# A change to a kernel

A Trainium2 kernel in raw Bass for eight cores. Each change is traced through the code before it is run; then its result is given, and at the end why.

## The inputs

From the reference program:

~~~python
D_MODEL = 2048
BATCH = 4
SEQ = 4096
DEPTH = 1
MIX_WIDTH = D_MODEL
POOL_WIDTH = MIX_WIDTH // 2
LRU_WIDTH = MIX_WIDTH - POOL_WIDTH
POOL_WINDOWS = (2, 4, 8, 16)
N_POOL_GROUPS = len(POOL_WINDOWS)
POOL_GROUP = POOL_WIDTH // N_POOL_GROUPS
LRU_HEADS = 8
LRU_HEAD_DIM = LRU_WIDTH // LRU_HEADS
CONV_WIDTH = 4
LRU_C = 8.0
N_MEM = 256
XATTN_HEADS = 4
XATTN_HEAD_DIM = D_MODEL // XATTN_HEADS
D_FF = 4 * D_MODEL
LN_EPS = 1e-5
DEEPNORM_ALPHA = (2.0 * DEPTH) ** 0.25
DEEPNORM_BETA = (8.0 * DEPTH) ** -0.25
def setup_inputs(seed: int = 0) -> dict:
    key = jax.random.key(seed)
    ks = jax.random.split(key, 32)
    f32 = jnp.float32
    def nrm(k, shape, scale):
        return jax.random.normal(k, shape, f32) * scale
    L = DEPTH
    u = jax.random.uniform(ks[10], (L, LRU_WIDTH), f32, 0.9, 0.999)
    s = u ** (1.0 / LRU_C)
    lam = jnp.log(s) - jnp.log1p(-s)
    return {
        "x": nrm(ks[0], (BATCH, SEQ, D_MODEL), 1.0),
        "mem": nrm(ks[1], (BATCH, N_MEM, D_MODEL), 1.0),
        "w_in": nrm(ks[2], (L, D_MODEL, POOL_WIDTH + 2 * LRU_WIDTH), D_MODEL ** -0.5),
        "conv_w": nrm(ks[3], (L, CONV_WIDTH, LRU_WIDTH), CONV_WIDTH ** -0.5),
        "conv_b": nrm(ks[4], (L, LRU_WIDTH), 0.01),
        "w_a": nrm(ks[5], (L, LRU_HEADS, LRU_HEAD_DIM, LRU_HEAD_DIM), LRU_HEAD_DIM ** -0.5),
        "b_a": nrm(ks[6], (L, LRU_HEADS, LRU_HEAD_DIM), 0.01),
        "w_x": nrm(ks[7], (L, LRU_HEADS, LRU_HEAD_DIM, LRU_HEAD_DIM), LRU_HEAD_DIM ** -0.5),
        "b_x": nrm(ks[8], (L, LRU_HEADS, LRU_HEAD_DIM), 0.01),
        "lru_lambda": lam,
        "w_pool": nrm(ks[11], (L, N_POOL_GROUPS, POOL_GROUP, POOL_GROUP), POOL_GROUP ** -0.5),
        "b_pool": nrm(ks[12], (L, N_POOL_GROUPS, POOL_GROUP), 0.01),
        "pool_scale": 1.0 + nrm(ks[13], (L, POOL_WIDTH), 0.1),
        "w_out": nrm(ks[14], (L, MIX_WIDTH, D_MODEL), MIX_WIDTH ** -0.5 * DEEPNORM_BETA),
        "ln1_g": 1.0 + nrm(ks[15], (L, D_MODEL), 0.05),
        "ln1_b": nrm(ks[16], (L, D_MODEL), 0.01),
        "w_q": nrm(ks[17], (L, D_MODEL, D_MODEL), D_MODEL ** -0.5),
        "w_k": nrm(ks[18], (L, D_MODEL, D_MODEL), D_MODEL ** -0.5),
        "w_v": nrm(ks[19], (L, D_MODEL, D_MODEL), D_MODEL ** -0.5 * DEEPNORM_BETA),
        "w_o": nrm(ks[20], (L, D_MODEL, D_MODEL), D_MODEL ** -0.5 * DEEPNORM_BETA),
        "ln2_g": 1.0 + nrm(ks[21], (L, D_MODEL), 0.05),
        "ln2_b": nrm(ks[22], (L, D_MODEL), 0.01),
        "w_ff1": nrm(ks[23], (L, D_MODEL, D_FF), D_MODEL ** -0.5 * DEEPNORM_BETA),
        "w_ff2": nrm(ks[24], (L, D_FF, D_MODEL), D_FF ** -0.5 * DEEPNORM_BETA),
        "ln3_g": 1.0 + nrm(ks[25], (L, D_MODEL), 0.05),
        "ln3_b": nrm(ks[26], (L, D_MODEL), 0.01),
    }
~~~

## The kernel

This version passes the check below. Parts that the changes do not touch are left out, as marked.

~~~python
import contextlib
import numpy as np
import concourse.bass as bass
import concourse.mybir as mybir
from concourse.bass_utils import run_bass_kernel_spmd
F32 = mybir.dt.float32
BF16 = mybir.dt.bfloat16
ALU = mybir.AluOpType
AF = mybir.ActivationFunctionType
D = 2048
SEQ = 4096
NB = 4
NCORE = 8
TOK = 2048
T = 1024
NPASS = 2
KC = 16
ALPHA = 2.0 ** 0.25
LN_EPS = 1e-5
NPP = 256
BW = 256
NSLOT = 6
NPRE = 16
C_CONVW, C_CONVB, C_BA, C_BX, C_LAM, C_BPOOL, C_PSCALE = 0, 32, 40, 48, 56, 64, 72
C_LN = 80
C_FLAG, C_OMF, C_RC = 176, 177, 178
P_CH, P_C, P_HBA, P_HBX, P_BPS, P_E, P_L = 0, 8, 16, 24, 32, 40, 48
P_SC = 512.0 ** -0.5
U_OFF, XC_OFF, THA_OFF, A_OFF, THI_OFF, UP_OFF, Q_OFF, R_OFF = 0, 3120, 6192, 8240, 10288, 12336, 14416, 15456
PORD = (3, 2, 1, 0)
JORD = (6, 7, 4, 5, 2, 3, 0, 1)
NSTG = 6
def head(p, i):
    if p:
        return i
    return i % 8 if i < 16 else JORD[i - 16]
def bigs(p, r):
    if not 0 <= r < 8:
        return []
    if p:
        return [("pool", r // 2, r % 2)]
    if r % 2 == 0:
        return [("gate", r, 0), ("gate", r + 1, 0)]
    return [("pool", r // 2, 0), ("pool", r // 2, 1)]
def plin_block(p, r):
    return {3: 0, 5: 1, 7: 2, 8: 3}.get(r) if p else {2: 0, 4: 1, 6: 2, 8: 3}.get(r)
def pd_u(p, i):
    return 0 if p or i < 16 else 3 * (3 * (i - 16) % 2)
def pd_big(p, r, h):
    return 3 if p else 3 * ((3 * r + 1 + h) % 2)
def pd_gx(p, i):
    return 2 if p or i >= 15 else 3
def kv_tasks(p, step):
    if p or not 2 <= step <= 22:
        return []
    return [step - 2] if step < 12 else [10 + 2 * (step - 12), 11 + 2 * (step - 12)]
def kv_units(t):
    h, i = divmod(t, 8)
    return 24 * h + (0, 2, 4, 8, 12, 14, 16, 20)[i]
def kv_groups(p, step):
    return [(t, u) for t in kv_tasks(p, step) for u in range(2 + 2 * (t % 4 // 2))]
def kv_store(t, u):
    h, i = divmod(t, 8)
    return 16 * h + (0, 0, 0, 4, 0, 0, 8, 12)[i] + u
# ... lines 65 to 67 left out
        for step in range(-2, 24 - 16 * p):
# ... lines 69 to 77 left out
def halves(li):
    if li == 0:
        return [(h, c) for c in range(4) for h in range(2)] + [(h, c) for h in range(2) for c in range(4, KC)]
    if li == 1:
        return [(h, c) for h in range(2) for c in range(KC)]
    return ([(0, c) for c in range(12)] + [(1, c) for c in range(4)] + [(0, c) for c in range(12, KC)]
            + [(1, c) for c in range(4, KC)])
HSEQ = [halves(li) for li in range(3)]
HLAST = [[max(n for n, (h2, c) in enumerate(HSEQ[li]) if h2 == h) for h in range(2)] for li in range(3)]
HFIRST = [[min(n for n, (h2, c) in enumerate(HSEQ[li]) if h2 == h) for h in range(2)] for li in range(3)]
def z_no(p, li, n):
    return 96 * p + 32 * li + n
def n_no(p, li, h, c):
    return 96 * p + 32 * li + 16 * h + c
def x_no(p, li, h, c):
    return 64 * p + 32 * li + 16 * h + c
def r_no(p, li, n):
    return 144 * p + (0, 32, 64)[li] + n
def f_no(p, r, n):
    return 76 * p + (0, 28, 44, 60)[r] + n
# ... lines 98 to 113 left out
    for step in range(-2, 24):
# ... lines 115 to 129 left out
        for li, name in ((0, "out"), (1, ""), (2, "f2")):
# ... lines 131 to 152 left out
    for first, last, name in sorted(uses):
# ... lines 154 to 159 left out
    def __init__(self, handle):
        self.h = handle
        self.n = 0
    def up(self, ins):
        ins.then_inc(self.h, 1)
        self.n += 1
        return self.n
def build_nc():
    nc = bass.Bass("TRN2", target_bir_lowering=False)
    def dram(name, shape, kind="ExternalInput"):
        return nc.dram_tensor(name, list(shape), F32, kind=kind).ap()
    xT = dram("xT", [D, TOK])
# ... lines 172 to 187 left out
    ms = nc.dram_tensor("ms", [4, 128, 4, 1024], BF16, kind="Internal").ap()
    ns = nc.dram_tensor("ns", [4, 128, 8, 512], BF16, kind="Internal").ap()
    outT = dram("outT", [D, TOK], kind="ExternalOutput")
    es = contextlib.ExitStack()
    with es:
        def sb(name, shape, dt):
            return es.enter_context(nc.sbuf_tensor(name, list(shape), dt))
        xf = sb("xf", [128, KC * T + 128], F32)
        xb = sb("xb", [128, KC, T], BF16)
# ... lines 197 to 204 left out
        ones = sb("ones", [128, 128], BF16)
# ... lines 206 to 209 left out
        G = [sb(f"G{i}", [128, T], F32) for i in range(4)]
        Bq = [sb(f"B{i}", [128, T], BF16) for i in range(2)]
        xhb = sb("xhb", [128, KC * 16], BF16)
        xhf = xhb.bitcast(F32)
        PD = [es.enter_context(nc.psum_tensor(f"pd{i}", [128, T], F32)) for i in range(4)]
        GB = [g.bitcast(BF16) for g in G]
        PB = [b.bitcast(BF16) for b in PD]
        xfB = xf.bitcast(BF16)
        PS = psum_buffers()
        SB = small_banks()
        RING = ring_plan()
        def sem(name):
            return es.enter_context(nc.semaphore(name))
        l_ring = [sem(f"l_ring{i}") for i in range(NSLOT)]
        l_pp, l_ws, l_mem, l_xh, l_x1 = (sem(n) for n in ("l_pp", "l_ws", "l_mem", "l_xh", "l_x1"))
        l_px = [[sem(f"l_px{i}_{q}") for q in range(4)] for i in range(3)]
# ... lines 226 to 231 left out
        m_out, m_stat, m_s, m_t, m_o, m_f1, m_f2 = (
            sem(n) for n in ("m_out", "m_stat", "m_s", "m_t", "m_o", "m_f1", "m_f2"))
        a_init, a_u, a_conv, a_bq, a_ta, a_ti, a_exp, a_exp2, a_mult = (
            sem(n) for n in ("a_init", "a_u", "a_conv", "a_bq", "a_ta", "a_ti", "a_exp", "a_exp2", "a_mult"))
        a_gate, a_halo, a_up, a_py, a_e, a_pt, a_relu = (
            sem(n) for n in ("a_gate", "a_halo", "a_up", "a_py", "a_e", "a_pt", "a_relu"))
        a_z2, a_std, a_x, a_xb, a_log = (sem(n) for n in ("a_z2", "a_std", "a_x", "a_xb", "a_log"))
        d_ones, d_par, d_uc, d_conv, d_cu, d_rst, d_y = (
            sem(n) for n in ("d_ones", "d_par", "d_uc", "d_conv", "d_cu", "d_rst", "d_y"))
        d_mix, d_cp, d_res, d_zb, d_var, d_norm, d_sq, d_kv, d_nb, d_p = (
            sem(n) for n in ("d_mix", "d_cp", "d_res", "d_zb", "d_var", "d_norm", "d_sq", "d_kv", "d_nb", "d_p"))
        d_step = Steps(sem("d_step"))
        def xfc(c):
            return xf[:, c * T:(c + 1) * T]
        def sv(off, i, width, lo, n):
            b = off + i * width
            return xf[:, b + lo:b + lo + n]
        def s_u(i, lo, n):
            return sv(U_OFF, i, 1040, lo, n)
        def s_up(i, lo, n):
            return sv(UP_OFF, i, 1040, lo, n)
        def s_xc(i):
            return sv(XC_OFF, i, 1024, 0, T)
        def s_tha(i, n=T):
            return sv(THA_OFF, i, 1024, 0, n)
        def s_a(i):
            return sv(A_OFF, i, 1024, 0, T)
        def s_thi(i):
            return sv(THI_OFF, i, 1024, 0, T)
        def s_qr(st, lo, n):
            return sv(Q_OFF if st % 2 == 0 else R_OFF, 0, 1040, lo, n)
        def memv(k):
            return GB[k // 8][:, (k % 8) * 256:(k % 8) * 256 + 256]
        def small(w, i, lo=0, n=4):
            return xhf[:, 32 * w + 4 * i + lo:32 * w + 4 * i + lo + n]
        def kvt(d, lo, n):
            return GB[2][:, d * 256 + lo:d * 256 + lo + n]
        def stg(n):
            i = n % NSTG
            return GB[2][:, 1024 + i * 512:1536 + i * 512] if i < 2 else GB[3][:, i * 512 - 1024:i * 512 - 512]
        def half(b, lo, n):
            return PD[1][:, 512 * b + lo:512 * b + lo + n]
        def bank(k):
            return PD[k // 2][:, (k % 2) * 512:(k % 2 + 1) * 512]
        def xfh(h, c):
            return xf[:, c * T + h * 512:c * T + h * 512 + 512]
        def xbh(h, c):
            return xb[:, c, h * 512:(h + 1) * 512]
        def gh(i, h):
            return G[i][:, h * 512:(h + 1) * 512]
        def zq(n):
            return Bq[n % 4 // 2][:, (n % 2) * 512:(n % 2 + 1) * 512]
        def zb(li, n):
            if li < 2:
                return xbh(*HSEQ[li][n])
            return GB[3][:, (n % 4) * 512:(n % 4 + 1) * 512]
        def col(t, c):
            return t[:, c:c + 1]
        def chain(p):
            return (24, 0, 16) if p == 0 else (8, 24, 0)
        def tensor_program(e):
            ps_free = {}
            def block(*name):
                s, n = RING[name]
                e.wait_ge(l_ring[s], 16 * n)
                return s
            def ready_bank(*banks):
                for k in banks:
                    if k in ps_free and (k == banks[0] or ps_free[k] != ps_free.get(banks[0])):
                        e.wait_ge(*ps_free[k])
            def ready(b):
                ready_bank(2 * b, 2 * b + 1)
            def release(b, sem, n):
                ps_free[2 * b] = ps_free[2 * b + 1] = (sem, n)
            def release_bank(k, sem, n):
                ps_free[k] = (sem, n)
            def take(key):
                b = PS[key]
                ready(b)
                return b
            def take_half(key):
                ready_bank(2 + SB[key])
                return SB[key]
            def proj_part(b, s, off, src, q):
                for k in range(4 * q, 4 * q + 4):
                    for tt in range(2):
                        ins = e.matmul(PD[b][:, tt * 512:(tt + 1) * 512], lhsT=ring[:, s, k * BW + off:k * BW + off + 128],
                                       rhs=src[:, k, tt * 512:(tt + 1) * 512], start=(k == 0), stop=(k == KC - 1))
                return ins
            def proj(b, s, off, src, done=None, n0=0, skip=0, between=None):
                for k in range(KC):
                    if done is not None:
                        e.wait_ge(done, n0 + skip + k + 1)
                    if between is not None:
                        between(k)
                    for tt in range(2):
                        ins = e.matmul(PD[b][:, tt * 512:(tt + 1) * 512], lhsT=ring[:, s, k * BW + off:k * BW + off + 128],
                                       rhs=src[:, k, tt * 512:(tt + 1) * 512], start=(k == 0), stop=(k == KC - 1))
                return ins
            def proj4(p, order, chunk):
# ... lines 332 to 346 left out
                for n in range(8):
                    release_bank(n, d_res, r_no(p, 0, n) + 1)
            def proj_half(k0, s, off, src, h, due=None, n0=0, between=None):
                ready_bank(k0)
                for k in range(KC):
                    if due is not None:
                        e.wait_ge(due, n0 + k + 1)
                    if between is not None:
                        between(k)
                    ins = e.matmul(bank(k0), lhsT=ring[:, s, k * BW + off:k * BW + off + 128],
                                   rhs=src[:, k, h * 512:(h + 1) * 512], start=(k == 0), stop=(k == KC - 1))
                return ins
            def stat(p, li, n):
                h, c = HSEQ[li][n]
                if n == HFIRST[li][h]:
                    ready_bank(4 + 2 * h, 5 + 2 * h)
                first, last = n == HFIRST[li][h], n == HLAST[li][h]
                e.wait_ge(d_zb, z_no(p, li, n) + 1)
                e.matmul(bank(4 + 2 * h), lhsT=ones[:], rhs=zb(li, n), start=first, stop=last)
                e.wait_ge(a_z2, z_no(p, li, n) + 1)
                e.matmul(bank(5 + 2 * h), lhsT=ones[:], rhs=zq(n), start=first, stop=last).then_inc(m_stat, 1)
                if last:
                    for k in (4 + 2 * h, 5 + 2 * h):
                        release_bank(k, d_var, 6 * p + 2 * li + h + 1)
            def kv_group(t, u):
                h, i = divmod(t, 8)
                s = block("kv", t)
# ... lines 374 to 381 left out
                elif i < 4:
                    e.wait_ge(d_kv, kv_units(8 * h) + 4)
                    for r in range(2):
                        for d in range(4):
# ... lines 386 to 388 left out
                else:
                    e.wait_ge(d_kv, kv_units(8 * h + 4) + 4)
                    for d in range(4):
                        o = d * 1024 + (u % 2) * 512
# ... lines 393 to 396 left out
            def halo(g, n):
                s = block("P", 0, n)
                b = take_half(("halo", n))
                if n == 0:
                    e.wait_ge(l_xh, 16)
                for h in range(2):
                    for k in range(KC):
                        o = k * BW + h * 128
                        ins = e.matmul(half(b, 16 * h, 16), lhsT=ring[:, s, o:o + 128], rhs=xhb[:, k * 16:(k + 1) * 16],
                                       start=(k == 0), stop=(k == KC - 1))
                ins.then_inc(m_halo, 1)
                release_bank(2 + b, a_halo, n + 1)
            def pool_linear(p, n, q):
                g = PORD[n]
                tt, h = divmod(q, 2)
                if p == 0 and n == 0 and q == 0:
                    e.wait_ge(l_ws, 48)
                e.wait_ge(d_mix, 8 * p + 2 * n + 2)
                b = take_half(("plin", p, n, q))
                for k in range(2):
                    ins = e.matmul(half(b, 0, 512), lhsT=wp[:, g, k, h * 128:(h + 1) * 128],
                                   rhs=tb[:, 2 * g + k, tt * 512:(tt + 1) * 512], start=(k == 0), stop=(k == 1))
                ins.then_inc(m_plin, 1)
                release_bank(2 + b, a_py, 16 * p + 4 * n + q + 1)
            def lru_gate(wt, b, i, j, done, freed):
                ready(b)
                for tt in range(2):
                    ins = e.matmul(PD[b][:, tt * 512:(tt + 1) * 512], lhsT=wt[:, j, :],
                                   rhs=Bq[i % 2][:, tt * 512:(tt + 1) * 512], start=True, stop=True)
                ins.then_inc(done, 1)
                release(b, freed, i + 1)
# ... lines 428 to 482 left out
                    if not groups:
                        for t, u in kv[4:]:
                            kv_group(t, u)
                        if lin is not None:
                            for q in range(4):
                                pool_linear(p, lin, q)
            def behind(p, li, n0, n1):
                due = list(range(n0, n1))
                def between(k):
                    if due and k % 4 == 3:
                        stat(p, li, due.pop(0))
                return between
            def out_groups(p, li, start, name, src, done, late):
                due = 0
                for n in range(start, 32):
                    h, c = HSEQ[li][n]
                    s = block(name, p, c // 2 + 24 * (li == 2))
                    if late is not None and n == 0:
                        ins = proj_half(n % 4, s, 0, src, h, *late)
                    else:
                        ins = proj_half(n % 4, s, (c % 2) * 128, src, h)
                    ins.then_inc(done, 1)
                    release_bank(n % 4, d_res, r_no(p, li, n + 48 * (li == 2)) + 1)
                    for _ in range(2):
                        if due <= n - 2:
                            stat(p, li, due)
                            due += 1
            def attention(p, h, behind_li, n0, n1):
                sm = [block("M", p, q) for q in range(4)]
                between = behind(p, behind_li, n0, n1)
                def turn(i):
                    k0 = 4 + 2 * h + i % 2
                    e.wait_ge(d_p, 8 * p + i + 1)
                    ready_bank(k0)
                    for c in range(8):
                        ins = e.transpose(out=PB[k0 // 2][:, (k0 % 2) * T + c * 128:(k0 % 2) * T + (c + 1) * 128],
                                          in_=tb[:, 8 + i % 4, c * 128:(c + 1) * 128], identity=idn[:])
                    ins.then_inc(m_t, 1)
                    release_bank(k0, a_pt, 8 * p + i + 1)
                for i in range(4 * h, 4 * h + 4):
                    b = i % 2
                    ready(b)
                    for k in range(KC):
                        if i % 4 == 0:
                            e.wait_ge(a_xb, x_no(p, 0, h, k) + 1)
                            between(k)
                        if i % 4 and k == 13:
                            turn(i - 1)
                        for hf in range(2):
                            o = (k % 4) * 1024 + hf * 512
                            ins = e.matmul(bank(2 * b + hf), lhsT=xb[:, k, i * 128:(i + 1) * 128],
                                           rhs=ring[:, sm[k // 4], o:o + 512], start=(k == 0), stop=(k == KC - 1))
                    ins.then_inc(m_s, 1)
                    release(b, a_e, 32 * p + 4 * i + 4)
                def weigh(s, c, lo, n):
                    for k in range(8):
                        o = k * 512 + (c % 4) * 128
                        ins = e.matmul(bank(c % 4)[:, lo:lo + n], lhsT=ring[:, s, o:o + 128],
                                       rhs=tb[:, k, h * 512 + lo:h * 512 + lo + n], start=(k == 0), stop=(k == 7))
                    return ins
                s = block("N", p, h, 0)
                e.wait_ge(a_pt, 8 * p + 4 * h + 3)
                for c in range(4):
                    ready_bank(c)
                    if c == 3:
                        turn(4 * h + 3)
                    weigh(s, c, 0, 384)
                e.wait_ge(a_pt, 8 * p + 4 * h + 4)
                due = 16 * h
                for c in range(KC):
                    if c < 4:
                        ins = weigh(s, c, 384, 128)
                    else:
                        if c % 4 == 0:
                            s = block("N", p, h, c // 4)
                        ready_bank(c % 4)
                        ins = weigh(s, c, 0, 512)
                    ins.then_inc(m_o, 1)
                    release_bank(c % 4, d_res, r_no(p, 1, 16 * h + c) + 1)
                    for _ in range(2):
                        if c >= 4 and due <= 16 * h + c - 3:
                            stat(p, 1, due)
                            due += 1
            for p in range(NPASS):
                if p:
                    between = behind(0, 2, 30, 32)
                    for j in range(8):
                        if j == 0:
                            e.wait_ge(l_x1, 64)
                        s = block("G", p, j // 2)
                        b = take(("gate", p, j))
                        proj(b, s, (j % 2) * 128, xb, between=between if j == 0 else None).then_inc(m_gate, 1)
                        release(b, a_gate, 8 * p + j + 1)
                lru(p)
                def mixed(k):
                    if k < 8:
                        e.wait_ge(a_py, 16 * p + 4 * (3 - k // 2) + 4)
                    else:
                        e.wait_ge(d_y, NPRE + 8 * p + (JORD.index(k - 8) if p == 0 else k - 8) + 1)
                ys = [8 + head(p, i) for i in range(24 - 16 * p - 8, 24 - 16 * p)]
                proj4(p, [6, 7, 4, 5, 2, 3] + ys[:6] + [0, 1] + ys[6:], mixed)
                out_groups(p, 0, 8, "out", tb, m_out, None)
                if p == 0:
                    e.wait_ge(l_id, 16)
                attention(p, 0, 0, 30, 32)
                attention(p, 1, 1, 13, 16)
                between = behind(p, 1, 29, 32)
                for n in range(24):
                    h, j = divmod(n, 12)
                    s = block("f1", p, j // 2)
                    ins = proj_half(n % 4, s, (j % 2) * 128, xb, h, a_xb if j == 0 else None, x_no(p, 1, h, 0),
                                    between if n == 0 else None)
                    ins.then_inc(m_f1, 1)
                    release_bank(n % 4, a_relu, f_no(p, 0, n) + 1)
                for r in range(4):
                    for j in range(0 if r else 12, KC):
                        n = f_no(p, r, j if r else j + 12)
                        s = block("f1", p, 8 * r + j // 2)
                        b = take(("f1", p, r, j))
                        proj(b, s, (j % 2) * 128, xb).then_inc(m_f1, 1)
                        release(b, a_relu, n + 1)
                    if r == 3:
# ... lines 605 to 609 left out
                            ins = proj(b, s, (c % 2) * 128, tb)
                        else:
                            ins = proj(b, s, 0, tb, d_sq, f_no(p, r, 0), 12 if r == 0 else 0)
                        ins.then_inc(m_f2, 1)
                        release(b, d_res, r_no(p, 2, 16 * r + c) + 1)
                out_groups(p, 2, 0, "f2", tb, m_f2, (d_sq, f_no(p, 3, 0)))
            for n in range(30, 32):
                stat(1, 2, n)
        def scalar_program(e):
            def pool_out(p, n, q):
                g = PORD[n]
                tt, h = divmod(q, 2)
                oc = 2 * g + h
                e.wait_ge(m_plin, 16 * p + 4 * n + 2 * tt + 2)
                e.activation(out=tb[:, oc, tt * 512:(tt + 1) * 512], in_=half(SB["plin", p, n, q], 0, 512),
                             func=AF.Identity, bias=col(dp, P_BPS + oc), scale=col(pp, C_PSCALE + oc)).then_inc(a_py, 1)
            def big_out(p, r, h):
                groups = bigs(p, r)
# ... lines 628 to 631 left out
                if kind == "gate":
                    e.wait_ge(m_gate, 8 * p + a + 1)
                    e.activation(out=tb[:, 8 + JORD[a], :], in_=src, func=AF.Gelu_apprx_tanh).then_inc(a_gate, 1)
                else:
                    e.wait_ge(m_pool, 8 * p + 2 * a + c + 1)
                    if a:
                        e.wait_ge(d_mix, 8 * p + 2 * (a - 1) + c + 1)
                    e.activation(out=s_up(c, 16, T), in_=src, func=AF.Copy).then_inc(a_up, 1)
            def lru(p):
                n, base, off = chain(p)
                for step in range(-2, n):
# ... lines 643 to 688 left out
                    if 0 <= step + 1 < n:
                        i, k = base + step + 1, (step + 1) % 3
                        e.wait_ge(d_conv, i + 1)
                        if i >= 2:
                            e.wait_ge(m_gx, i - 1)
                        e.activation(out=Bq[i % 2][:], in_=s_xc(k), func=AF.Copy).then_inc(a_bq, 1)
                    if lin is not None and not early:
                        for q in range(4):
                            pool_out(p, lin, q)
                    big_out(p, ahead, 1)
                    if step + 2 < n:
                        i, k = base + step + 2, (step + 2) % 3
                        e.wait_ge(m_u, i + 1)
                        if i >= 3:
                            e.wait_ge(d_cu, i - 2)
                        if p == 1 and step == -2:
                            e.wait_ge(st_out, 32 * KC)
                        e.activation(out=s_u(k, 16, T), in_=PD[pd_u(p, step + 2)][:, :], func=AF.Copy).then_inc(a_u, 1)
            def square(p, li, n):
                h, c = HSEQ[li][n]
                e.wait_ge(d_res, r_no(p, li, n + 48 * (li == 2)) + 1)
                if n >= 4 or li:
                    e.wait_ge(m_stat, z_no(p, li, n) - 3 if n >= 4 else z_no(p, li, 0))
                else:
                    e.wait_ge(m_gx, NPRE + 8 * p + 8)
                e.activation(out=zq(n), in_=xfh(h, c), func=AF.Square).then_inc(a_z2, 1)
            def deviation(p, li, h):
                i = 6 * p + 2 * li + h + 1
                e.wait_ge(d_var, i)
                e.activation(out=gh(1, h), in_=gh(1, h), func=AF.Ln, bias=LN_EPS).then_inc(a_log, 1)
                e.wait_ge(a_log, i)
                e.activation(out=gh(1, h), in_=gh(1, h), func=AF.Exp, scale=-0.5).then_inc(a_std, 1)
            def scale(p, li, h, c0, c1):
                cg = C_LN + 32 * li
                for c in range(c0, c1):
                    e.wait_ge(d_norm, n_no(p, li, h, c) + 1)
                    e.activation(out=xfh(h, c), in_=gh(2, c % 2), func=AF.Identity, bias=col(pp, cg + 16 + c),
                                 scale=col(pp, cg + c)).then_inc(a_x, 1)
                    if li < 2:
                        e.activation(out=xbh(h, c), in_=gh(2, c % 2), func=AF.Identity, bias=col(pp, cg + 16 + c),
                                     scale=col(pp, cg + c)).then_inc(a_xb, 1)
            def squares(p, li):
                for n in range(32):
                    square(p, li, n)
                    if n == HLAST[li][0] + 2:
                        deviation(p, li, 0)
                    elif n > HLAST[li][0] + 2 and n <= HLAST[li][0] + 10:
                        c = 2 * (n - HLAST[li][0] - 3)
                        scale(p, li, 0, c, c + 2)
            def attention(p, h, li, lh):
                def expo(i):
                    e.wait_ge(d_nb, 8 * p + i + 1)
                    if i >= 4:
                        e.wait_ge(m_t, 8 * p + i - 3)
                    for hd in range(4):
                        ins = e.activation(out=tb[:, 8 + i % 4, hd * 256:(hd + 1) * 256],
                                           in_=PD[i % 2][:, hd * 256:(hd + 1) * 256], func=AF.Exp, scale=P_SC,
                                           bias=small(1, i, hd, 1), accum_out=small(2, i, hd, 1))
                        ins.then_inc(a_e, 1)
                def turned(i):
                    k0 = 4 + 2 * h + i % 2
                    e.wait_ge(m_t, 8 * p + i + 1)
                    e.activation(out=tb[:, 0:8, i * 128:(i + 1) * 128],
                                 in_=PB[k0 // 2][:, (k0 % 2) * T:(k0 % 2 + 1) * T].rearrange("p (c t) -> p c t", t=128),
                                 func=AF.Copy).then_inc(a_pt, 1)
                i0 = 4 * h
                deviation(p, li, lh)
                scale(p, li, lh, 0, 2)
                for i in range(3):
                    expo(i0 + i)
                    scale(p, li, lh, 3 * i + 2, 3 * i + 4)
                    turned(i0 + i)
                    scale(p, li, lh, 3 * i + 4, 3 * i + 5)
                expo(i0 + 3)
                scale(p, li, lh, 11, 12)
                turned(i0 + 3)
                for c in range(KC):
                    square(p, 1, 16 * h + c)
                    if c < 4:
                        scale(p, li, lh, 12 + c, 13 + c)
            def relu(n, b, out):
                e.wait_ge(m_f1, n + 1)
                if n % 76 >= 2:
                    e.wait_ge(d_sq, n - 1)
                e.activation(out=out, in_=b, func=AF.Relu).then_inc(a_relu, 1)
# ... lines 774 to 803 left out
        def vector_program(e):
            def after(n):
                e.wait_ge(d_step.h, n)
# ... lines 807 to 939 left out
            def residual(x, done, m, src, a, w):
                e.wait_ge(done, m)
                if w is not None:
                    e.wait_ge(*w)
                if a:
                    ins = e.scalar_tensor_tensor(out=x, in0=x, scalar=ALPHA, in1=src, op0=ALU.mult, op1=ALU.add)
                else:
                    ins = e.tensor_tensor(out=x, in0=x, in1=src, op=ALU.add)
                ins.then_inc(d_res, 1)
            def cast(p, li, n):
                h, c = HSEQ[li][n]
                e.wait_ge(d_res, r_no(p, li, n + 48 * (li == 2)) + 1)
                if li == 2 and n >= 4:
                    e.wait_ge(m_stat, z_no(p, li, n) - 3)
                e.tensor_copy(out=zb(li, n), in_=xfh(h, c)).then_inc(d_zb, 1)
            def moments(p, li, h):
                if p == 0 and li == 0 and h == 0:
                    for i in range(NSTG):
                        e.wait_ge(st_kv[i], 16 * len(range(i, 64, NSTG)))
                e.wait_ge(m_stat, z_no(p, li, HLAST[li][h]) + 1)
                after(d_step.up(e.tensor_scalar(out=gh(0, h), in0=bank(4 + 2 * h), scalar1=1.0 / D, scalar2=None,
                                                op0=ALU.mult)))
                after(d_step.up(e.tensor_tensor(out=gh(1, h), in0=gh(0, h), in1=gh(0, h), op=ALU.mult)))
                e.scalar_tensor_tensor(out=gh(1, h), in0=bank(5 + 2 * h), scalar=1.0 / D, in1=gh(1, h),
                                       op0=ALU.mult, op1=ALU.subtract).then_inc(d_var, 1)
            def shift(p, li, h):
                e.wait_ge(a_std, 6 * p + 2 * li + h + 1)
                after(d_step.up(e.scalar_tensor_tensor(out=gh(0, h), in0=gh(0, h), scalar=-1.0, in1=gh(1, h),
                                                       op0=ALU.mult, op1=ALU.mult)))
            def normal(p, li, h, c0, c1):
                for c in range(c0, c1):
                    t = gh(2, c % 2)
                    if li < 2 and x_no(0, li, h, c) >= 2:
                        e.wait_ge(a_xb, x_no(p, li, h, c) - 1)
                    elif li < 2 and p:
                        e.wait_ge(a_x, 96 * p)
                    elif li == 2 and 16 * h + c >= 2:
                        e.wait_ge(a_x, n_no(p, li, h, c) - 1)
                    elif li == 2:
                        e.wait_ge(a_xb, 64 * (p + 1))
                    after(d_step.up(e.tensor_tensor(out=t, in0=xfh(h, c), in1=gh(1, h), op=ALU.mult)))
                    e.tensor_tensor(out=t, in0=t, in1=gh(0, h), op=ALU.add).then_inc(d_norm, 1)
            def residuals(p, li):
                for n in range(32):
                    h, c = HSEQ[li][n]
                    if li == 0:
                        src = bank(n if n < 8 else n % 4)
                        residual(xfh(h, c), m_out, 32 * p + n + 1, src, True, (l_xf[c], 16 * (p + 1)))
                    else:
                        residual(xfh(h, c), m_f2, 80 * p + 48 + n + 1, bank(n % 4), False, None)
                    cast(p, li, n)
                    if n == HLAST[li][0] + 2:
                        moments(p, li, 0)
                    elif n > HLAST[li][0] + 2 and n <= HLAST[li][0] + 10:
                        c = 2 * (n - HLAST[li][0] - 3)
                        if c == 0:
                            shift(p, li, 0)
                        normal(p, li, 0, c, c + 2)
            def attention(p, h, li, lh):
                def maxima(i):
                    e.wait_ge(m_s, 8 * p + i + 1)
                    after(d_step.up(e.tensor_reduce(out=small(0, i), in_=PD[i % 2][:, :].rearrange("p (h m) -> p h m", m=256),
                                                    axis=mybir.AxisListType.X, op=ALU.max, negate=True)))
                    e.tensor_scalar(out=small(1, i), in0=small(0, i), scalar1=P_SC, scalar2=None,
                                    op0=ALU.mult).then_inc(d_nb, 1)
                def normalise(i):
                    e.wait_ge(a_e, 32 * p + 4 * i + 4)
                    after(d_step.up(e.reciprocal(out=small(3, i), in_=small(2, i))))
                    for hd in range(4):
                        pt = tb[:, 8 + i % 4, hd * 256:(hd + 1) * 256]
                        ins = e.tensor_scalar(out=pt, in0=pt, scalar1=small(3, i, hd, 1), scalar2=None, op0=ALU.mult)
                    ins.then_inc(d_p, 1)
                i0 = 4 * h
                moments(p, li, lh)
                shift(p, li, lh)
                normal(p, li, lh, 0, 2)
                for i in range(4):
                    maxima(i0 + i)
                    normal(p, li, lh, 3 * i + 2, 3 * i + 3)
                    normalise(i0 + i)
                    if i < 3:
                        normal(p, li, lh, 3 * i + 3, 3 * i + 5)
                for c in range(KC):
                    n = 16 * h + c
                    residual(xfh(h, c), m_o, 32 * p + n + 1, bank(c % 4), True, (a_x, n_no(p, 0, h, c) + 1))
                    cast(p, 1, n)
                    if c < 4:
                        normal(p, li, lh, 12 + c, 13 + c)
            def squared(n, out, src):
                e.wait_ge(a_relu, n + 1)
                e.tensor_tensor(out=out, in0=src, in1=src, op=ALU.mult).then_inc(d_sq, 1)
            e.memset(ones[:], 1.0).then_inc(d_ones, 1)
            e.memset(car_h[:], 0.0).then_inc(d_ones, 1)
            e.memset(car_u[:], 0.0).then_inc(d_ones, 1)
            e.wait_ge(a_init, 2)
# ... lines 1035 to 1072 left out
        def gpsimd_program(e):
            used = {}
            def load(name, src, done, n):
                s = RING[name][0]
                if s in used:
                    e.wait_ge(*used[s])
                e.dma_start(out=ring[:, s], in_=src).then_inc(l_ring[s], 16)
                used[s] = (done, n)
            def load_part(dst, src, t0, q, done):
                e.dma_start(out=dst[:, 4 * q:4 * q + 4, :], in_=src[512 * q:512 * q + 512, t0:t0 + T].rearrange(
                    "(k p) t -> p k t", p=128)).then_inc(done, 16)
            def load_kv(t):
                h, i = divmod(t, 8)
                load(("kv", t), (w_k, w_q, w_v, w_o)[i // 2][2 * h + i % 2], m_kv, kv_units(t + 1))
            load_part(xb, xpT, 0, 0, l_px[0][0])
            for step in range(-2, 23):
# ... lines 1089 to 1115 left out
                    load_part(tb, xpT, T, step - 3, l_px[1][step - 3])
                if step == 7:
                    e.dma_start(out=wp[:], in_=w_pool.rearrange("g (k p) n -> p g k n", p=128)).then_inc(l_ws, 16)
                    e.dma_start(out=idn[:], in_=ident[:, :]).then_inc(l_id, 16)
                    e.dma_start(out=xhb[:, :].rearrange("p (k t) -> p k t", t=16),
                                in_=xhT.rearrange("(k p) t -> p k t", p=128)).then_inc(l_xh, 16)
                if 8 <= step < 12:
                    if step == 8:
                        e.wait_ge(m_u, 8)
                    load_part(xb, xT, 0, step - 8, l_px[2][step - 8])
            for p in range(NPASS):
                if p:
                    for b in range(4):
                        load(("G", p, b), w_in[8 + b], m_gate, 8 * p + 2 * b + 2)
                    for b in range(4):
                        load(("L", p, b), w_in[4 + b], m_u, 24 + 2 * b + 2)
# ... lines 1132 to 1153 left out
        def sync_program(e):
            def store_kv(t, u):
                h, i = divmod(t, 8)
                n = kv_store(t, u)
                e.wait_ge(d_kv, kv_units(t) + u + 1)
                if i < 4:
                    k = 2 * u % 4
                    dst = ms[2 * (t % 2) + u // 2, :, k:k + 2, h * 256:(h + 1) * 256]
                    src = stg(n).rearrange("p (k m) -> p k m", m=256)
                else:
                    dst = ns[2 * (t % 2) + u % 2, :, 2 * h + u // 2, :]
                    src = stg(n)
                e.dma_start(out=dst, in_=src).then_inc(st_kv[n % NSTG], 16)
# ... lines 1167 to 1185 left out
            def _(e):
                tensor_program(e)
            @block.scalar
            def _(e):
                scalar_program(e)
            @block.vector
            def _(e):
                vector_program(e)
            @block.gpsimd
            def _(e):
                gpsimd_program(e)
            @block.sync
            def _(e):
                sync_program(e)
    return nc
def _prep_inputs(inputs):
# ... lines 1202 to 1204 left out
    def blocks(w):
        K, N = w.shape
        b = w.reshape(K // D, KC, 128, N // BW, BW).transpose(0, 3, 2, 1, 4)
        return np.ascontiguousarray(b).reshape(K // D * (N // BW), 128, KC * BW)
    def fold(w):
        return np.ascontiguousarray(w.reshape(4, 4, 128, 2, 1024).transpose(0, 3, 2, 1, 4)).reshape(8, 128, KC * BW)
# ... lines 1211 to 1216 left out
    def cols(v, n):
        return np.asarray(v, np.float32).reshape(n, 128).T
# ... lines 1219 to 1229 left out
    for core in range(NCORE):
# ... lines 1231 to 1246 left out
_NC_CACHE = {}
def kernel(**inputs):
    in_maps = _prep_inputs(inputs)
    if "nc" not in _NC_CACHE:
        _NC_CACHE["nc"] = build_nc()
    nc = _NC_CACHE["nc"]
    res = run_bass_kernel_spmd(nc, in_maps, core_ids=list(range(NCORE)))
    out = np.empty((NB, SEQ, D), np.float32)
    for core in range(NCORE):
        b, half = core // 2, core % 2
        out[b, half * TOK:(half + 1) * TOK, :] = res.results[core]["outT"].T
    return out
~~~

## The check

Each version is built for the chip and then run in the instruction-level simulator with its race detector on. The run must end, and the outputs must be finite and agree with the reference within bounds. A version can fail by a data race, a semaphore race, a deadlock, NaN or inf, wrong values, a read of memory that it has not written, or a refusal by the build. The simulator fills memory that was never written with NaN and refuses most reads of bytes that still belong to an earlier tile. The race detector takes semaphore waits and drains, with what follows from them, as order. Queue order serves between TensorE's matmuls and transposes, except in the row-tile case below; on another engine it does not order a compute instruction's write after an earlier compute instruction's read, whatever the distance. It also counts as data races, when nothing orders them, two engines on one PSUM bank and 32-partition quadrant, reads included; two matmuls from different row tiles of one tiling mode into one bank and quadrant; and two Pool instructions in which different Q7 cores both read or both write the same 16 partitions, the cores being counted from each operand's start partition. A wait on an engine's compute instruction covers its earlier compute instructions. Most reads of SBUF or PSUM bytes last written under another tensor's name are refused, padding included.

## Change 1, to the kernel above

~~~diff
--- before.py
+++ after.py
@@ -84,9 +84,12 @@
             + [(1, c) for c in range(4, KC)])
 HSEQ = [halves(li) for li in range(3)]
 HLAST = [[max(n for n, (h2, c) in enumerate(HSEQ[li]) if h2 == h) for h in range(2)] for li in range(3)]
-HFIRST = [[min(n for n, (h2, c) in enumerate(HSEQ[li]) if h2 == h) for h in range(2)] for li in range(3)]
-def z_no(p, li, n):
-    return 96 * p + 32 * li + n
+PAIRS = [[(h, c // 2, n) for n, (h, c) in enumerate(HSEQ[li]) if c % 2] for li in range(3)]
+PLAST = [[max(m for m, (h2, q, n) in enumerate(PAIRS[li]) if h2 == h) for h in range(2)] for li in range(3)]
+PFIRST = [[min(m for m, (h2, q, n) in enumerate(PAIRS[li]) if h2 == h) for h in range(2)] for li in range(3)]
+PAIR_AT = [{n: m for m, (h, q, n) in enumerate(PAIRS[li])} for li in range(3)]
+def z_no(p, li, m):
+    return 48 * p + 16 * li + m
 def n_no(p, li, h, c):
     return 96 * p + 32 * li + 16 * h + c
 def x_no(p, li, h, c):
@@ -238,8 +241,8 @@
         a_z2, a_std, a_x, a_xb, a_log = (sem(n) for n in ("a_z2", "a_std", "a_x", "a_xb", "a_log"))
         d_ones, d_par, d_uc, d_conv, d_cu, d_rst, d_y = (
             sem(n) for n in ("d_ones", "d_par", "d_uc", "d_conv", "d_cu", "d_rst", "d_y"))
-        d_mix, d_cp, d_res, d_zb, d_var, d_norm, d_sq, d_kv, d_nb, d_p = (
-            sem(n) for n in ("d_mix", "d_cp", "d_res", "d_zb", "d_var", "d_norm", "d_sq", "d_kv", "d_nb", "d_p"))
+        d_mix, d_cp, d_res, d_zb, d_zz, d_var, d_norm, d_sq, d_kv, d_nb, d_p = (
+            sem(n) for n in ("d_mix", "d_cp", "d_res", "d_zb", "d_zz", "d_var", "d_norm", "d_sq", "d_kv", "d_nb", "d_p"))
         d_step = Steps(sem("d_step"))
         def xfc(c):
             return xf[:, c * T:(c + 1) * T]
@@ -279,12 +282,15 @@
             return xb[:, c, h * 512:(h + 1) * 512]
         def gh(i, h):
             return G[i][:, h * 512:(h + 1) * 512]
-        def zq(n):
-            return Bq[n % 4 // 2][:, (n % 2) * 512:(n % 2 + 1) * 512]
-        def zb(li, n):
+        def pair(li, m):
+            h, q, n = PAIRS[li][m]
+            return xf[:, 2 * q * T:2 * q * T + 2 * T].rearrange("p (k t) -> p k t", t=T)[:, :, h * 512:(h + 1) * 512]
+        def zp(li, m, w):
+            h, q, n = PAIRS[li][m]
             if li < 2:
-                return xbh(*HSEQ[li][n])
-            return GB[3][:, (n % 4) * 512:(n % 4 + 1) * 512]
+                return xbh(h, 2 * q + w)
+            i = 2 * w + m % 2
+            return GB[3][:, i * 512:(i + 1) * 512]
         def col(t, c):
             return t[:, c:c + 1]
         def chain(p):
@@ -356,15 +362,15 @@
                     ins = e.matmul(bank(k0), lhsT=ring[:, s, k * BW + off:k * BW + off + 128],
                                    rhs=src[:, k, h * 512:(h + 1) * 512], start=(k == 0), stop=(k == KC - 1))
                 return ins
-            def stat(p, li, n):
-                h, c = HSEQ[li][n]
-                if n == HFIRST[li][h]:
+            def stat(p, li, m):
+                h = PAIRS[li][m][0]
+                first, last = m == PFIRST[li][h], m == PLAST[li][h]
+                if first:
                     ready_bank(4 + 2 * h, 5 + 2 * h)
-                first, last = n == HFIRST[li][h], n == HLAST[li][h]
-                e.wait_ge(d_zb, z_no(p, li, n) + 1)
-                e.matmul(bank(4 + 2 * h), lhsT=ones[:], rhs=zb(li, n), start=first, stop=last)
-                e.wait_ge(a_z2, z_no(p, li, n) + 1)
-                e.matmul(bank(5 + 2 * h), lhsT=ones[:], rhs=zq(n), start=first, stop=last).then_inc(m_stat, 1)
+                e.wait_ge(d_zb, z_no(p, li, m) + 1)
+                e.matmul(bank(4 + 2 * h), lhsT=ones[:], rhs=zp(li, m, 0), start=first, stop=last)
+                e.wait_ge(d_zz, z_no(p, li, m) + 1)
+                e.matmul(bank(5 + 2 * h), lhsT=ones[:], rhs=zp(li, m, 1), start=first, stop=last).then_inc(m_stat, 1)
                 if last:
                     for k in (4 + 2 * h, 5 + 2 * h):
                         release_bank(k, d_var, 6 * p + 2 * li + h + 1)
@@ -486,8 +492,8 @@
                         if lin is not None:
                             for q in range(4):
                                 pool_linear(p, lin, q)
-            def behind(p, li, n0, n1):
-                due = list(range(n0, n1))
+            def behind(p, li, m0, m1):
+                due = list(range(m0, m1))
                 def between(k):
                     if due and k % 4 == 3:
                         stat(p, li, due.pop(0))
@@ -503,13 +509,12 @@
                         ins = proj_half(n % 4, s, (c % 2) * 128, src, h)
                     ins.then_inc(done, 1)
                     release_bank(n % 4, d_res, r_no(p, li, n + 48 * (li == 2)) + 1)
-                    for _ in range(2):
-                        if due <= n - 2:
-                            stat(p, li, due)
-                            due += 1
-            def attention(p, h, behind_li, n0, n1):
+                    if due < 16 and PAIRS[li][due][2] <= n - 2:
+                        stat(p, li, due)
+                        due += 1
+            def attention(p, h, behind_li, m0, m1):
                 sm = [block("M", p, q) for q in range(4)]
-                between = behind(p, behind_li, n0, n1)
+                between = behind(p, behind_li, m0, m1)
                 def turn(i):
                     k0 = 4 + 2 * h + i % 2
                     e.wait_ge(d_p, 8 * p + i + 1)
@@ -548,7 +553,7 @@
                         turn(4 * h + 3)
                     weigh(s, c, 0, 384)
                 e.wait_ge(a_pt, 8 * p + 4 * h + 4)
-                due = 16 * h
+                due = 8 * h
                 for c in range(KC):
                     if c < 4:
                         ins = weigh(s, c, 384, 128)
@@ -559,13 +564,12 @@
                         ins = weigh(s, c, 0, 512)
                     ins.then_inc(m_o, 1)
                     release_bank(c % 4, d_res, r_no(p, 1, 16 * h + c) + 1)
-                    for _ in range(2):
-                        if c >= 4 and due <= 16 * h + c - 3:
-                            stat(p, 1, due)
-                            due += 1
+                    if c >= 4 and PAIRS[1][due][2] <= 16 * h + c - 3:
+                        stat(p, 1, due)
+                        due += 1
             for p in range(NPASS):
                 if p:
-                    between = behind(0, 2, 30, 32)
+                    between = behind(0, 2, 15, 16)
                     for j in range(8):
                         if j == 0:
                             e.wait_ge(l_x1, 64)
@@ -584,9 +588,9 @@
                 out_groups(p, 0, 8, "out", tb, m_out, None)
                 if p == 0:
                     e.wait_ge(l_id, 16)
-                attention(p, 0, 0, 30, 32)
-                attention(p, 1, 1, 13, 16)
-                between = behind(p, 1, 29, 32)
+                attention(p, 0, 0, 15, 16)
+                attention(p, 1, 1, 6, 8)
+                between = behind(p, 1, 14, 16)
                 for n in range(24):
                     h, j = divmod(n, 12)
                     s = block("f1", p, j // 2)
@@ -613,8 +617,7 @@
                         ins.then_inc(m_f2, 1)
                         release(b, d_res, r_no(p, 2, 16 * r + c) + 1)
                 out_groups(p, 2, 0, "f2", tb, m_f2, (d_sq, f_no(p, 3, 0)))
-            for n in range(30, 32):
-                stat(1, 2, n)
+            stat(1, 2, 15)
         def scalar_program(e):
             def pool_out(p, n, q):
                 g = PORD[n]
@@ -705,13 +708,16 @@
                             e.wait_ge(st_out, 32 * KC)
                         e.activation(out=s_u(k, 16, T), in_=PD[pd_u(p, step + 2)][:, :], func=AF.Copy).then_inc(a_u, 1)
             def square(p, li, n):
-                h, c = HSEQ[li][n]
+                m = PAIR_AT[li].get(n)
+                if m is None:
+                    return
                 e.wait_ge(d_res, r_no(p, li, n + 48 * (li == 2)) + 1)
-                if n >= 4 or li:
-                    e.wait_ge(m_stat, z_no(p, li, n) - 3 if n >= 4 else z_no(p, li, 0))
-                else:
+                if z_no(p, li, m) >= 2:
+                    e.wait_ge(d_zz, z_no(p, li, m) - 1)
+                if li == 0 and m < 2:
                     e.wait_ge(m_gx, NPRE + 8 * p + 8)
-                e.activation(out=zq(n), in_=xfh(h, c), func=AF.Square).then_inc(a_z2, 1)
+                e.activation(out=Bq[m % 2][:, :].rearrange("p (k t) -> p k t", t=512), in_=pair(li, m),
+                             func=AF.Square).then_inc(a_z2, 1)
             def deviation(p, li, h):
                 i = 6 * p + 2 * li + h + 1
                 e.wait_ge(d_var, i)
@@ -946,17 +952,27 @@
                 else:
                     ins = e.tensor_tensor(out=x, in0=x, in1=src, op=ALU.add)
                 ins.then_inc(d_res, 1)
-            def cast(p, li, n):
-                h, c = HSEQ[li][n]
-                e.wait_ge(d_res, r_no(p, li, n + 48 * (li == 2)) + 1)
-                if li == 2 and n >= 4:
-                    e.wait_ge(m_stat, z_no(p, li, n) - 3)
-                e.tensor_copy(out=zb(li, n), in_=xfh(h, c)).then_inc(d_zb, 1)
+            def pair_sum(p, li, n):
+                m = PAIR_AT[li].get(n)
+                if m is not None:
+                    e.wait_ge(d_res, r_no(p, li, n + 48 * (li == 2)) + 1)
+                    if li == 2 and m >= 2:
+                        e.wait_ge(m_stat, z_no(p, li, m) - 1)
+                    h, c = HSEQ[li][n]
+                    e.tensor_tensor(out=zp(li, m, 0), in0=xfh(h, c - 1), in1=xfh(h, c), op=ALU.add).then_inc(d_zb, 1)
+            def square_sum(p, li, n):
+                m = PAIR_AT[li].get(n)
+                if m is not None:
+                    e.wait_ge(a_z2, z_no(p, li, m) + 1)
+                    if li == 2 and m >= 2:
+                        e.wait_ge(m_stat, z_no(p, li, m) - 1)
+                    e.tensor_tensor(out=zp(li, m, 1), in0=Bq[m % 2][:, 0:512], in1=Bq[m % 2][:, 512:1024],
+                                    op=ALU.add).then_inc(d_zz, 1)
             def moments(p, li, h):
                 if p == 0 and li == 0 and h == 0:
                     for i in range(NSTG):
                         e.wait_ge(st_kv[i], 16 * len(range(i, 64, NSTG)))
-                e.wait_ge(m_stat, z_no(p, li, HLAST[li][h]) + 1)
+                e.wait_ge(m_stat, z_no(p, li, PLAST[li][h]) + 1)
                 after(d_step.up(e.tensor_scalar(out=gh(0, h), in0=bank(4 + 2 * h), scalar1=1.0 / D, scalar2=None,
                                                 op0=ALU.mult)))
                 after(d_step.up(e.tensor_tensor(out=gh(1, h), in0=gh(0, h), in1=gh(0, h), op=ALU.mult)))
@@ -987,7 +1003,10 @@
                         residual(xfh(h, c), m_out, 32 * p + n + 1, src, True, (l_xf[c], 16 * (p + 1)))
                     else:
                         residual(xfh(h, c), m_f2, 80 * p + 48 + n + 1, bank(n % 4), False, None)
-                    cast(p, li, n)
+                    pair_sum(p, li, n)
+                    square_sum(p, li, n - 1)
+                    if n == 31:
+                        square_sum(p, li, 31)
                     if n == HLAST[li][0] + 2:
                         moments(p, li, 0)
                     elif n > HLAST[li][0] + 2 and n <= HLAST[li][0] + 10:
@@ -1022,9 +1041,12 @@
                 for c in range(KC):
                     n = 16 * h + c
                     residual(xfh(h, c), m_o, 32 * p + n + 1, bank(c % 4), True, (a_x, n_no(p, 0, h, c) + 1))
-                    cast(p, 1, n)
+                    pair_sum(p, 1, n)
+                    if c:
+                        square_sum(p, 1, n - 1)
                     if c < 4:
                         normal(p, li, lh, 12 + c, 13 + c)
+                square_sum(p, 1, 16 * h + 15)
             def squared(n, out, src):
                 e.wait_ge(a_relu, n + 1)
                 e.tensor_tensor(out=out, in0=src, in1=src, op=ALU.mult).then_inc(d_sq, 1)
@@ -1119,10 +1141,10 @@
                     e.dma_start(out=idn[:], in_=ident[:, :]).then_inc(l_id, 16)
                     e.dma_start(out=xhb[:, :].rearrange("p (k t) -> p k t", t=16),
                                 in_=xhT.rearrange("(k p) t -> p k t", p=128)).then_inc(l_xh, 16)
-                if 8 <= step < 12:
-                    if step == 8:
+                if 10 <= step < 14:
+                    if step == 10:
                         e.wait_ge(m_u, 8)
-                    load_part(xb, xT, 0, step - 8, l_px[2][step - 8])
+                    load_part(xb, xT, 0, step - 10, l_px[2][step - 10])
             for p in range(NPASS):
                 if p:
                     for b in range(4):
~~~

### Trace

1. The hunks in order:
 - `HFIRST` goes; `PAIRS`, `PLAST`, `PFIRST` and `PAIR_AT` come; `z_no` becomes 48p + 16li + m.
 - New semaphore `d_zz`.
 - `zq`, `zb` become `pair` (a view of `xf`) and `zp` (`xb` for li < 2, `GB[3]` for li = 2).
 - `stat` works per pair, waiting `d_zb` and `d_zz`; banks 4 to 7 as before.
 - `behind`, `out_groups` and `attention` on TensorE use new ranges.
 - ScalarE `square` squares a pair into a whole `Bq[m % 2]`.
 - VectorE `cast` becomes `pair_sum` and `square_sum`; `moments` waits `PLAST`.
 - The `xb` load on `l_px[2]` moves from steps 8–11 to 10–13.

2. Pair tables. li = 0: n = 2(h0), 3(h1), 6(h0), 7(h1), then 9, 11, …, 19 (h0), 21, …, 31 (h1). So `PFIRST` = [0, 1] and `PLAST` = [9, 15]. li = 1: n = 2m + 1, h0 for m 0–7. Firsts are [0, 8], lasts [7, 15]. li = 2: n = 2m + 1, with m 0–5 h0, 6–7 h1, 8–9 h0, 10–15 h1; firsts [0, 6], lasts [9, 15]. Each has 16 pairs, so 48 per pass matches `z_no`. In every order (h, c−1) precedes (h, c), so waiting for n's `d_res` covers both residuals.

3. Is every pair issued to `stat` exactly once?
 - `out_groups` li = 0 starts at n = 8: pairs 0 to 5 at n = 8 to 13 (n = 12: 9 ≤ 10; n = 13: 11 ≤ 11), pair 6 at 15, pair 9 at 21, pair 14 at 31. Pair 15 comes from `attention(p, 0, 0, 15, 16)` at k = 3.
 - li = 1, h = 0: pair 0 at c = 4 (1 ≤ 1), pair 1 at c = 6 (3 ≤ 3), pair 5 at c = 14. Pairs 6 and 7 come from `attention(p, 1, 1, 6, 8)`. For h = 1, 8 to 13 are inline, then `behind(p, 1, 14, 16)`.
 - li = 2: pair 0 at n = 3, pair 14 at n = 31. Pair 15 falls in the gate of pass 1, or in `stat(1, 2, 15)`.
 The order is increasing, so the `m_stat` counts hold.

4. Does `Bq` lose data? `square` waits `d_zz >= z - 1`, exactly the completion of the sum of pair m − 2 in the same buffer. At p = 1, m = 0 that is 47, pair 46. For z = 0 and 1 there is no older sum, and `m_gx, NPRE + 8 * p + 8` ends the LRU matmuls' reads. The write covers 2 × 512 and `square_sum` reads columns 0–511 and 512–1023. In pass 1 the LRU writes `Bq` after `d_conv, i + 1`. If the VectorE call order, partly left out, runs the whole of pass 0's residuals first, that wait covers the sums; those call lines are not printed.

5. Are the `xb` bytes free for sums? For li = 0, `residual` waits `m_out`, which comes after TensorE's LRU reads of `xb`. For li = 1, `m_o` of half h comes after all score matmuls of that half, and `pair_sum` waits the resulting `d_res`. `square_sum` writes `xbh(h, 2q+1)` later still. Later `scale` overwrites `xb` and `xf`: d_norm ← a_std ← d_var ← `m_stat` at `PLAST[li][h]`, and every stat of h is at or before that. `square`'s read of `xf` on the same ScalarE queue reaches that chain through a_z2, `square_sum`, d_zz and stat, so queue order is not needed.

6. `GB[3]` in li = 2: slot 2w + m % 2, four slots of 512 bf16, exactly 2048 elements. Reuse at m ≥ 2 waits `m_stat >= z - 1`, the stat of m − 2, for both w. For m < 2, `pair_sum` waits `d_res`, which follows `m_f2`, behind the feed-forward's `d_sq` waits; `square_sum` runs after `a_z2`, itself after that `d_res`.

7. Can VectorE, ScalarE and TensorE wait in a circle? VectorE at trip n runs residual n, pair_sum n, square_sum n − 1.
 - First trips, li = 0: square_sum(2) at n = 3 needs ScalarE's square of n = 2, needing `d_res` 3, already given. Pair 2 (n = 6) needs d_zz 1, given at n = 3; pair 3 needs 2, given at n = 4.
 - Middle: `moments` at n = 21 needs m_stat 10. TensorE issues stat 9 after projection 21, whose bank 1 needs residual 17. Stat 9 needs the sum of n = 19, made at trip 20. ScalarE's square(21) needs `d_res` 22, given before `moments`. At trip 24 square_sum(23) needs ScalarE past scale(0, 2), which needs normal at trip 22. This closes.
 - Last: square_sum(31) is called at n = 31, and square(31) has no scale after trip 29 before it.
 - li = 2: pair_sum m at n = 2m + 1 needs stat m − 2, at TensorE n = 2m − 1, whose bank needs residual 2m − 5. No circle.

8. The attention loop: at c = 2 VectorE waits for square(1). ScalarE reaches it after square(0) (returns), scale(12), which needs normal 12 from trip c = 0. Normal 14 follows; its `a_xb` wait is for c = 12, already scaled. After the loop `square_sum(16h + 15)` needs only square at c = 15. In `attention(1)`, stats 6 and 7 fall at k = 3 and 7 of the first score tile, before `m_s`; `moments(p, 1, 0)` can then finish.

9. PSUM: the first stat of each half calls `ready_bank`. Li = 0 h1 (pair 1, at n = 9) waits `d_res` of residuals 6 and 7 for banks 6, 7. Li = 1 h0 waits `a_pt` for banks 4, 5. The last stat releases both to `d_var`, ahead of the next transposes.

10. Operands: the pair view keeps partitions in dim 0, with step T and 512 inside. Both VectorE inputs start at partition 0, so the different-quadrant hang that the Trainium skill describes does not arise. Stat rhs and `ones` are bf16. Rounding the pair sums of the squares once more in bf16 adds a relative error near 2^-9 before fp32 sums over 2048 features, of little weight for LayerNorm.

11. The load moved to steps 10–13 still waits `m_u, 8`, so `xb` is no longer read by the first eight u projections. The later reads start with u 16 around TensorE step 14. Would the loader block on a ring slot freed only after u 16? The slot order sits in the left-out part of `gpsimd_program` and `ring_plan`; six slots and the printed kv schedule suggest the freeing step is earlier, but this is not fully shown. Left-out uses of the removed names cannot be checked either.

12. Weighing: no printed line breaks. The riskiest new access is ScalarE's overwrite of `Bq[m % 2]` against VectorE's read, closed by `e.wait_ge(d_zz, z_no(p, li, m) - 1)`. The remaining doubt is the load shift and the left-out lines. The forecast is a pass.

Verdict before the run: it passes the check (chance of passing: 80 in 100).

### Result

The version passed the check. It also gave the right result on a Trainium2 chip.

## Why change 1 passed

A near version failed with a data race:

~~~text
RaceCondition: Single-core race (core 0)
WRITE(xb) without proper synchronization with prior op READ(xb) which is PE instruction #3546, but this WRITE is only synchronized with PE instructions through #3528.
Prior Instruction I-4303 :  PE Matmult out=[dt.float32@pd3_set+512:[[1024, 128], [1, 512]]] in=[dt.bfloat16@xb_set+1536:[[16384, 128], [1, 512]], dt.bfloat16@ones_set:[[128, 128], [1, 128]]] start_tensor_calc=True stop_tensor_calc=False tile_size=(128, 128) tile_position=(0, 0)  update:S[m_stat]++1
[cut]
~~~

From that version to this one:

~~~diff
--- before.py
+++ after.py
@@ -953,5 +953,5 @@
                     ins = e.tensor_tensor(out=x, in0=x, in1=src, op=ALU.add)
                 ins.then_inc(d_res, 1)
-            def sums(p, li, n):
+            def pair_sum(p, li, n):
                 m = PAIR_AT[li].get(n)
                 if m is not None:
@@ -961,5 +961,6 @@
                     h, c = HSEQ[li][n]
                     e.tensor_tensor(out=zp(li, m, 0), in0=xfh(h, c - 1), in1=xfh(h, c), op=ALU.add).then_inc(d_zb, 1)
-                m = PAIR_AT[li].get(n - 1)
+            def square_sum(p, li, n):
+                m = PAIR_AT[li].get(n)
                 if m is not None:
                     e.wait_ge(a_z2, z_no(p, li, m) + 1)
@@ -1003,7 +1004,8 @@
                     else:
                         residual(xfh(h, c), m_f2, 80 * p + 48 + n + 1, bank(n % 4), False, None)
-                    sums(p, li, n)
+                    pair_sum(p, li, n)
+                    square_sum(p, li, n - 1)
                     if n == 31:
-                        sums(p, li, 32)
+                        square_sum(p, li, 31)
                     if n == HLAST[li][0] + 2:
                         moments(p, li, 0)
@@ -1040,8 +1042,10 @@
                     n = 16 * h + c
                     residual(xfh(h, c), m_o, 32 * p + n + 1, bank(c % 4), True, (a_x, n_no(p, 0, h, c) + 1))
-                    sums(p, 1, n)
+                    pair_sum(p, 1, n)
+                    if c:
+                        square_sum(p, 1, n - 1)
                     if c < 4:
                         normal(p, li, lh, 12 + c, 13 + c)
-                sums(p, 1, 16 * h + 16)
+                square_sum(p, 1, 16 * h + 15)
             def squared(n, out, src):
                 e.wait_ge(a_relu, n + 1)
~~~

The pass rests on `d_zz` rising once per pair, in pair order, because `stat` waits `z_no(p, li, m) + 1` and `square` waits `z_no(p, li, m) - 1`. The place easiest to break is the join between the two attention halves. With h = 0, `square_sum(p, 1, 16 * h + 15)` sums pair 7 (n = 15). With h = 1 the loop begins at n = 16, and `if c:` stops a second sum of n = 15.

The near version had no such line. `sums(p, 1, 16)` at the end of h = 0 and again at c = 0 of h = 1 both took `PAIR_AT[li].get(n - 1)`, which is pair 7. In pass 0 the first brings `d_zz` to 24 and the second to 25. Pair 8 needs 16 + 8 + 1 = 25, so its `stat` could read `zp(1, 8, 1)`, `xbh(1, 1)`, before its sum was written.

The message fits. `xb_set+1536` is c = 1, h = 1; `pd3_set+512` is bank 7; `start_tensor_calc=True` is the first pair of that half. The writer is not named, but the instruction numbers point to pair 8's square sum. In the near version it runs at n = 18, after `residual` has waited for the `m_o` of c = 2. The read is the second matmul of the `stat` at c = 4, which comes 8 + 8 + 2 = 18 matmuls after the one that raises that `m_o`, and 3546 − 3528 is 18. Nothing orders that write after the read. The rule, from the code, is that a count stands for its producer only if each producer raises it as often as the count assumes, here once.

The trace in hindsight. The forecast was right. Steps 4 to 8 carry the verdict: `Bq` reuse, `xb` and `GB[3]` reuse, and the wait chains all recount correctly. A gap remains: step 3 asked "Is every pair issued to `stat` exactly once?" but nothing asked the same of `square_sum`. Step 4's count depends on that, and step 8 reached the last call without naming `if c:`. Step 11 rested on left-out lines and a guess about ring slots. The result settles that doubt, along with the left-out uses of removed names and the `Bq` reuse that step 4 made depend on the call order.

To carry over. When a consumer waits on a running count and its producer lags one trip behind in a loop that is split into parts, count the producer's calls at the join between the parts: each item must raise the semaphore as often as the count assumes, here once.
